# A change to a kernel

A Trainium2 kernel in raw Bass. Each change is traced through the code before it is run; then its result is given, and at the end why.

## The inputs

From the reference program:

~~~python
D_MODEL = 1024
BATCH = 1
SEQ = 1024
DEPTH = 1
DEC_BATCH = 8
DEC_SEQ = 4
PAST_LEN = 8192
PAGE_SIZE = 128
D_RG = D_MODEL
RG_BLOCKS = 8
RG_BLOCK_W = D_RG // RG_BLOCKS
RG_C = 8.0
CONV_W = 4
D_SSD = D_MODEL
SSD_HEAD_DIM = 64
SSD_HEADS = D_SSD // SSD_HEAD_DIM
SSD_GROUPS = 2
SSD_STATE = 128
SSD_CHUNK = 128
D_SSD_CONV = D_SSD + 2 * SSD_GROUPS * SSD_STATE
D_XA = D_MODEL
MEM_HEADS = 4
MEM_HEAD_DIM = D_XA // MEM_HEADS
N_MEM = 256
D_MIX = D_RG + D_SSD + D_XA
IN_SIZES = (D_RG, D_RG, D_SSD_CONV, D_SSD, SSD_HEADS, D_XA, D_XA)
D_IN = sum(IN_SIZES)
DEEPNORM_ALPHA = (2 * DEPTH) ** 0.25
DEEPNORM_BETA = (8 * DEPTH) ** -0.25
LN_EPS = 1e-5
RMS_EPS = 1e-5
kernel_name = 'hymba_style_rglru_ssd_memxattn_step'
~~~

The reference program's inputs, by name, type and shape:

~~~text
x_prompt: float32 [1, 1024, 1024]
x_sample: float32 [8, 4, 1024]
mem_prompt: float32 [1, 256, 1024]
state_rg_conv: float32 [1, 8, 3, 1024]
state_rg_h: float32 [1, 8, 1024]
state_ssd_conv: float32 [1, 8, 3, 1536]
state_ssd_h: float32 [1, 8, 16, 64, 128]
cache_mem_k: float32 [1, 8, 256, 4, 256]
cache_mem_v: float32 [1, 8, 256, 4, 256]
w_in: float32 [1, 1024, 6672]
rg_conv_w: float32 [1, 4, 1024]
rg_conv_b: float32 [1, 1024]
w_rg_a: float32 [1, 8, 128, 128]
b_rg_a: float32 [1, 1024]
w_rg_i: float32 [1, 8, 128, 128]
b_rg_i: float32 [1, 1024]
rg_lambda: float32 [1, 1024]
ssd_conv_w: float32 [1, 4, 1536]
ssd_conv_b: float32 [1, 1536]
ssd_dt_bias: float32 [1, 16]
ssd_a_log: float32 [1, 16]
ssd_d: float32 [1, 16]
ssd_norm_g: float32 [1, 1024]
w_mem_k: float32 [1, 1024, 1024]
w_mem_v: float32 [1, 1024, 1024]
w_out: float32 [1, 3072, 1024]
ln_g: float32 [1, 1024]
ln_b: float32 [1, 1024]
~~~

## The kernel

This version passes the check below. Parts that the changes do not touch are left out, as marked.

~~~python
from contextlib import ExitStack
import concourse.bass as bass
from concourse import mybir
import numpy as np
F32 = mybir.dt.float32
F32R = mybir.dt.float32r
ALU = mybir.AluOpType
ACT = mybir.ActivationFunctionType
AX = mybir.AxisListType
P = 128
D = 1024
NT = D // P
SEQ, NB, DS = 1024, 8, 4
ST = NB * DS
T = SEQ + ST
# ... lines 16 to 21 left out
NG, HG, HD, NS = 2, 8, 64, 128
NH = NG * HG
Q = 128
NC = SEQ // Q
# ... lines 26 to 30 left out
RAW, SLOTS = 3, 3
D_BCAST, D_TURN = 10, 13
STEPS = 2 * NC + NG
AHEAD = SLOTS - 1
PARTS = 4
U_RG = 0
U_ORG = U_RG + 2 * NT
U_XBC = U_ORG + 8
# ... lines 39 to 56 left out
IN_SHAPES = dict(
    xT=(P, NT, T), memT=(P, NT, NM), w_stream=(UNITS, P, UNIT), w_dt=(P, NT, NH),
    rg_par=(P, NT, 8), rg_state=(P, NT, NB * K1), rg_h0=(P, NT, NB), w_rg=(NT, P, 2, P),
# ... lines 60 to 65 stand in the diff
    h_sample=(NB, P, D), mem_kT=(P, NT, NM), mem_v=(P, 2, D),
)
class Steps:
    def __init__(self, eng, sem):
        self.eng, self.sem, self.n = eng, sem, 0
    def did(self, ins):
        ins.then_inc(self.sem, 1)
        self.n += 1
    def settle(self):
        self.eng.wait_ge(self.sem, self.n)
# ... lines 76 to 79 left out
def hybrid_step(nc, A, O):
    with ExitStack() as top:
        def sem(name):
            return top.enter_context(nc.semaphore(name))
        def sb(stack, name, shape, dt=F32):
            return stack.enter_context(nc.sbuf_tensor(name, shape, dt))
# ... lines 86 to 98 left out
        mix = sb(top, "mix", [P, NT, T])
        wraw = sb(top, "wraw", [P, RAW, UNIT])
        whi = sb(top, "whi", [P, SLOTS, UNIT], F32R)
        wlo = sb(top, "wlo", [P, SLOTS, UNIT], F32R)
        ident = sb(top, "ident", [P, P])
# ... lines 104 to 109 stand in the diff
        cg = top.enter_context(ExitStack())
        s_acs = sb(cg, "s_acs", [P, T], F32R)
        s_tok = sb(cg, "s_tok", [P, NTT, 48])
        s_dec = sb(cg, "s_dec", [P, 16, NH])
        s_sel = sb(cg, "s_sel", [P, NH, HD], F32R)
        s_nsel = sb(cg, "s_nsel", [P, NH], F32R)
# ... lines 116 to 140 left out
        with ExitStack() as c:
            d_ts = sb(c, "d_ts", [48, T])
            d_da = sb(c, "d_da", [NH, T])
            d_acum = sb(c, "d_acum", [NH, T])
            d_keep = sb(c, "d_keep", [NH, Q + ST])
            d_al = sb(c, "d_al", [NH, 16])
            d_el = sb(c, "d_el", [NH, 16])
            d_lw = sb(c, "d_lw", [NH, T])
            d_dg = d_lw[:, 0:16 * NH].rearrange("p (a b) -> p a b", b=NH)
            d_ones = d_lw[:, 16 * NH:16 * NH + P]
# ... lines 151 to 175 stand in the diff
        e_xd3 = whi[0:3 * ST, free, :].rearrange("p (g c) -> p g c", g=NG)
        e_bt3 = wlo[0:3 * ST, free, 0:NG * NS].rearrange("p (g n) -> p g n", g=NG)
# ... lines 178 to 209 left out
        unit_landed = [sem(f"unit_landed{i}") for i in range(RAW)]
# ... lines 211 to 237 left out
        dw_in, d_in = sem("dw_in"), sem("d_in")
        d_hi, d_lo = sem("d_hi"), sem("d_lo")
# ... lines 240 to 244 left out
        k_turned = sem("k_turned")
        k_seg, k_bcast = sem("k_seg"), sem("k_bcast")
# ... lines 247 to 252 stand in the diff
        e_hi, e_lo = sem("e_hi"), sem("e_lo")
        e_b, e_hm = sem("e_b"), sem("e_hm")
# ... lines 255 to 322 left out
        def _(sp):
            loaded = [0]
            def load_units(upto):
                first, loaded[0] = loaded[0], max(loaded[0], upto)
                for n in range(first, upto):
                    if n >= RAW:
                        sp.wait_ge(*split_ready(n - RAW))
                    sp.dma_start(wraw[:, n % RAW, :], A["w_stream"][n]).then_inc(unit_landed[n % RAW], 16)
            sp.dma_start(mix[:, 0, :], A["xT"][:, 0, :]).then_inc(x_in[0], 16)
            load_units(1)
            for k in range(1, NT):
                sp.dma_start(mix[:, k, :], A["xT"][:, k, :]).then_inc(x_in[k], 16)
            load_units(2)
            sp.dma_start(r_par[:], A["rg_par"]).then_inc(rpar_in, 16)
            sp.dma_start(r_state[:], A["rg_state"]).then_inc(rpar_in, 16)
            sp.dma_start(r_h0[:], A["rg_h0"]).then_inc(rpar_in, 16)
            sp.dma_start(ident[:], A["c_ident"]).then_inc(ident_in, 16)
            for dst, src in ((d_w[:], A["w_dt"].rearrange("p k h -> p (k h)")), (d_hp[:, 0:2], A["head_par"]),
                             (s_cp[:], A["chan_par"]), (s_bat[:], A["c_batch"]), (c_par[:], A["ssd_par"]),
                             (c_state[:], A["ssd_state"])):
                sp.dma_start(dst, src).then_inc(dw_in, 16)
            load_units(RAW)
            for i in range(NT):
                if i >= 2:
                    sp.wait_ge(rg_gates, 6 * (i - 1))
                sp.dma_start(r_w[:, i % 2, :], A["w_rg"][i].rearrange("p a c -> p (a c)")).then_inc(rw_in[i % 2], 16)
                load_units(2 * i + 2 + RAW)
            load_units(U_ORG + AHEAD)
            enter_after(sp, "R")
# ... lines 352 to 359 stand in the diff
            for n in range(U_Z + AHEAD - RAW, U_Z + AHEAD):
                sp.wait_ge(*split_ready(n))
            def load_state(b):
                sp.dma_start(e_h[:, b % 2, :], A["h0T"][b]).then_inc(hs_in[b % 2], 16)
            def store_state(b):
                sp.wait_ge(e_hd, NG * (b + 1))
                sp.dma_start(O["h_sample"][b], e_h[:, b % 2, :]).then_inc(hs_out[b % 2], 16)
            load_state(0)
            load_state(1)
            for b in range(2, NB):
                store_state(b - 2)
                sp.wait_ge(hs_out[b % 2], 16 * (b // 2))
# ... lines 372 to 374 left out
            sp.wait_ge(k_hd, 2 * NC)
            sp.dma_start(O["h_prompt"], k_h[:]).then_inc(stored, 16)
            enter_after(sp, "K")
            sp.dma_start(m_raw, A["memT"]).then_inc(m_in, 16)
            for i in range(2):
                sp.wait_ge(hs_out[i], 16 * NB // 2)
            load_units(U_OSSD + AHEAD)
            sp.wait_ge(kt_evac, NT)
            sp.dma_start(O["mem_kT"], kT[:]).then_inc(stored, 16)
            sp.wait_ge(v_evac, 2)
            sp.dma_start(O["mem_v"], vm[:]).then_inc(stored, 16)
            load_units(U_Q + AHEAD)
            enter_after(sp, "O1")
            def load_cache(n):
                if n >= 2:
                    sp.wait_ge(b_used, n - 1)
                src = A["cache_k"][n] if n < NB else A["cache_v"][n - NB]
                sp.dma_start(b_kv[:, n % 2, :], src.rearrange("p a c -> p (a c)")).then_inc(b_in[n % 2], 16)
# ... lines 393 to 401 left out
            for i, (c0, w) in enumerate(LN_COLS):
                for n, obs in ln_pieces(i):
                    sp.wait_ge(ln_y, n + 1)
                    sp.dma_start(O["y"][:, obs, c0:c0 + w], o_res[:, obs, c0:c0 + w]).then_inc(y_out, 16)
            sp.wait_ge(stored, 96)
            sp.wait_ge(y_out, 16 * sum(LN_PIECES))
        @block.gpsimd
        def _(pool):
            def lo_units(a, b):
                for n in range(a, b):
# ... lines 412 to 414 left out
                    nc.gpsimd.tensor_tensor(lo_of(n), wraw[:, n % RAW, :], hi_of(n).bitcast(F32),
                                            ALU.subtract).then_inc(lo_done, 1)
            nc.gpsimd.memset(ones[:], 1.0).then_inc(const_set, 1)
            nc.gpsimd.memset(eps[:], EPS).then_inc(const_set, 1)
            nc.gpsimd.memset(s_acs[:].bitcast(F32), 0.0).then_inc(const_set, 1)
# ... lines 420 to 423 left out
            gtt = nc.gpsimd.tensor_tensor
            def decayed_x(e):
                q, tt = step_shape(e)
                g = e % 2
                pool.wait_ge(k_xt, e + 1)
                if e >= 4:
                    pool.wait_ge(k_st, e - 3)
# ... lines 431 to 433 left out
            def decay_state(h, col, g, done):
                hv = h.rearrange("p (h d) -> p h d", h=HG)
                gtt(hv, hv, s_dec[:, col, HG * g:HG * g + HG].unsqueeze(2).to_broadcast([P, HG, HD]),
                    ALU.mult).then_inc(done, 1)
            def decay_prompt_state(e):
                g = e % 2
# ... lines 440 to 445 stand in the diff
            for e in range(STEPS):
                if e >= 2:
# ... lines 448 to 452 left out
                    gtt(e_bm[:, e % 2, :], e_bt3[:, g, :].bitcast(F32), s_bat[:, b:b + 1].to_broadcast([3 * ST, NS]),
                        ALU.mult).then_inc(e_b, 1)
                    pool.wait_ge(k_turned, e + 1)
# ... lines 456 to 464 stand in the diff
                    pool.wait_ge(z_sqd, k + 1)
                    if k % 4 > 1:
                        pool.wait_ge(z_ssd, k - 1 - k // 4)
                    nc.gpsimd.tensor_tensor(z_ss[:, k // 4, :], z_ss[:, k // 4, :], z_sq[:], ALU.add).then_inc(z_ssd, 1)
            lo_units(U_OSSD + AHEAD, UNITS)
            for i, (c0, w) in enumerate(LN_COLS):
                for ob in range(1, NT - (i == LN_LAST)):
# ... lines 472 to 474 left out
                    gtt(o_acc[:, i, 0:w], o_acc[:, i, 0:w] if ob > 1 else o_res[:, 0, c0:c0 + w], o_res[:, ob, c0:c0 + w],
                        ALU.add).then_inc(ln_acc, 1)
        @block.tensor
        def _(pe):
            mm = nc.tensor.matmul
# ... lines 480 to 547 left out
            def out_normalised(turn_samples):
# ... lines 549 to 566 left out
                def sums(i):
                    w = LN_COLS[i][1]
                    pe.wait_ge(ln_acc, (NT - 1) * i + NT - 1)
                    mm(bank[:, 6, 0:w], ones[:], o_acc[:, i, 0:w], start=True, stop=True).then_inc(ln_mean, 1)
                def squares(i):
                    w = LN_COLS[i][1]
                    pe.wait_ge(ln_sq, i + 1)
                    mm(bank[:, 7, 0:w], ones[:], o_sq[:, 0, 0:w], start=True, stop=True).then_inc(ln_var, 1)
# ... lines 575 to 593 left out
                mm(bank[:, 6, 0:w], ones[:], o_res[:, NT - 1, c0:c0 + w], start=False, stop=True).then_inc(ln_mean, 1)
# ... lines 595 to 640 left out
            def before_scan(e):
                q, tt = step_shape(e)
                g = e % 2
                tk = slice(tt * P, tt * P + q)
                mask = s_maskr if e >= 2 else s_smaskr
                if e == 0:
                    pe.wait_ge(proj_evac, 3 * (NT + 1 + XBC))
# ... lines 648 to 655 stand in the diff
                for t in range(4):
                    nc.tensor.transpose(bank[0:q, 0, t * P:(t + 1) * P], mix[:, 4 * g + t, tk], ident[:])
                    if e >= 2:
                        mm(bank[:, 1, 2 * P + t * DS:2 * P + (t + 1) * DS],
                           e_h[:, b % 2, 512 * g + t * P:512 * g + (t + 1) * P],
                           bc[:, 2 + g, SEQ + DS * b:SEQ + DS * (b + 1)], start=True, stop=True)
                nc.tensor.transpose(bank[0:q, 1, 0:P], bc[:, g, tk], ident[:])
                mm(bank[0:q, 1, P:P + q], bc[:, g, tk], bc[:, 2 + g, tk], start=True, stop=True).then_inc(k_turned, 1)
                if e:
                    pe.wait_ge(k_exp, e)
                banks = 1 if q < Q else 2
                hn = HG // banks
# ... lines 668 to 673 stand in the diff
                    mm(o, s_acs[:, tk], s_nsel[:, h0:h0 + hn].unsqueeze(2).to_broadcast([P, hn, q]),
                       start=False, stop=False, skip_group_check=True)
                    last = mm(o, identr[0:q, 0:q], mask[0:q, 0:q].unsqueeze(1).to_broadcast([q, hn, q]),
                              start=False, stop=True, skip_group_check=True)
# ... lines 678 to 685 left out
                if e >= 2:
# ... lines 687 to 689 left out
                    mm(bank[:, 6, :], e_bm[:, e % 2, :], e_xd3[:, g, :], start=True, stop=True).then_inc(e_st, 1)
            def finish_step(e):
                q, tt = step_shape(e)
                g = e % 2
                if e:
                    pe.wait_ge(k_yd, e)
                if e >= 2:
                    pe.wait_ge(*((k_hd, e - 3) if e >= 4 else (k_zero, 1)))
                    for t in range(4):
                        mm(bank[:, 4, t * Q:(t + 1) * Q], k_h[:, (4 * g + t) * P:(4 * g + t + 1) * P],
                           bc[:, 2 + g, tt * P:tt * P + Q], start=True, stop=True)
                pe.wait_ge(k_m, e + 1)
# ... lines 702 to 712 stand in the diff
            for e in range(STEPS):
                before_scan(e)
                if e:
                    finish_step(e - 1)
            finish_step(STEPS - 1)
# ... lines 718 to 745 left out
            for k in range(NT):
                def bank_free(c):
                    if k == 0:
                        pe.wait_ge(*((k_yd, STEPS) if c else (k_exp, STEPS)))
# ... lines 750 to 814 left out
            pe.wait_ge(a_od, NC)
# ... lines 816 to 847 left out
        def _(act):
# ... lines 849 to 851 left out
            def hi_units(upto):
                for n in range(his[0], min(upto, UNITS)):
                    act.wait_ge(unit_landed[n % RAW], 16 * (n // RAW + 1))
                    if n >= SLOTS:
                        act.wait_ge(*((proj_ready, 3 * (J_XG + NT)) if n >= U_OXA + SLOTS else unit_used(n - SLOTS)))
                    fn(hi_of(n), wraw[:, n % RAW, :], ACT.Copy).then_inc(hi_done, 1)
                his[0] = max(his[0], min(upto, UNITS))
            def evac(j, c, dst):
                act.wait_ge(proj_ready, 3 * j + c + 1)
                fn(dst[:, CW * c:CW * c + CW], bank[:, 3 * (j % 2) + c, 0:CW], ACT.Copy).then_inc(proj_evac, 1)
            def evac_padded(j, c, dst):
                act.wait_ge(proj_ready, 3 * j + c + 1)
                src = bank[:, 3 * (j % 2) + c, 0:CW]
                if c < 2:
                    fn(dst[:, K1 + CW * c:K1 + CW * c + CW], src, ACT.Copy).then_inc(proj_evac, 1)
                else:
                    fn(dst[:, K1 + CW * c:K1 + SEQ], src[:, 0:LP], ACT.Copy)
                    fn(padded_samples(dst)[:, :, K1:], src[:, LP:CW].rearrange("p (b i) -> p b i", i=DS),
                       ACT.Copy).then_inc(proj_evac, 1)
            def gate_thirds(j, dst):
                for c in range(3):
                    act.wait_ge(proj_ready, 3 * j + c + 1)
                    fn(dst[:, CW * c:CW * c + CW], bank[:, 3 * (j % 2) + c, 0:CW], ACT.Tanh, scale=0.5).then_inc(gate_tanh, 1)
# ... lines 875 to 880 left out
            def mix_hi_part(s, k, cols=slice(0, T)):
                fn(o_mh[s][:, mix_tile(s, k), cols], mix[:, k, cols], ACT.Copy).then_inc(mix_hi, 1)
            def load_part(n):
# ... lines 884 to 889 left out
                act.dma_start(o_part[s][:, n % PARTS, :], (scratch if s else A["xT"])[:, ob, cols]).then_inc(
# ... lines 891 to 904 left out
            for k in range(NT):
                act.wait_ge(x_in[k], 16)
                fn(xh[:, k, :], mix[:, k, :], ACT.Copy).then_inc(x_hi, 1)
# ... lines 908 to 911 left out
            fn(d_wh[:], d_w[:], ACT.Copy).then_inc(d_hi, 1)
# ... lines 913 to 915 left out
            fn(identr[:], ident[:], ACT.Copy).then_inc(ident_r, 1)
            act.wait_ge(rpar_ready, 1)
            for i in range(NT):
# ... lines 919 to 937 left out
                fn(r_t[:, cols], r_th[:, cols], ACT.Tanh, scale=cp, bias=cp).then_inc(rg_decay, 1)
# ... lines 939 to 942 left out
                fn(r_xpad[:, cols], r_t[:, cols], ACT.Sqrt, scale=-0.25).then_inc(rg_root, 1)
            end_phase(act, "R")
            def ssd_prelude(q):
                if q == -1:
                    act.wait_ge(d_zero, 1)
                    act.wait_ge(dw_in, 96)
                    for c in range(3):
                        act.wait_ge(proj_ready, 3 * J_DT + c + 1)
# ... lines 951 to 957 stand in the diff
                    own.did(fn(s_nsel[:], d_c3[:], ACT.Copy, scale=-1.0))
                    own.did(fn(d_hp[:, 2:3], d_hp[:, 1:2], ACT.Exp))
                if q == 1:
                    softplus_exp(1, d_da[:])
                if q == 2:
                    softplus_log(1, d_acum[:], d_lw[:])
# ... lines 964 to 969 stand in the diff
                if q == 8:
                    act.wait_ge(d_rows, 1)
# ... lines 972 to 975 left out
                mix_hi_part(0, k)
            ssd_prelude(-1)
# ... lines 978 to 984 stand in the diff
                    evac_padded(J_XBC + k, c, c_xpad)
                hi_units(min(U_XBC + k + SLOTS + 1, U_Z + AHEAD))
                for i, cols in enumerate(conv_parts(k)):
# ... lines 988 to 990 left out
                    cols = slice(K1 + cols.start, K1 + cols.stop)
                    fn(c_t[:, cols], c_y[:, k % 2, cols], ACT.Tanh).then_inc(c_tanh, 1)
# ... lines 993 to 1000 stand in the diff
                    fn(k_L[:, e % 2].rearrange("p (a h) i -> p a (h i)", a=2), bank[:, 2:4, :], ACT.Exp).then_inc(k_exp, 1)
                else:
# ... lines 1003 to 1011 stand in the diff
                    fn(e_bt3[0:ST, e, :], e_bt[:, e, :], ACT.Copy)
                    fn(e_bt3[ST:2 * ST, e, :], e_bt[:, e, :], ACT.Copy)
                    act.wait_ge(k_dec, e + 1)
                    xd = e_xd[:, e].rearrange("p h d -> p (h d)")
                    fn(e_xd3[0:ST, e, :], xd, ACT.Copy)
                    fn(e_xd3[2 * ST:3 * ST, e, :], xd, ACT.Copy).then_inc(e_hi, 1)
# ... lines 1018 to 1020 left out
            def deviations(g):
                for c in range(3):
                    act.wait_ge(z_sum, 3 * g + c + 1)
                    fn(z_ss[:, g, CW * c:CW * c + CW], bank[:, 3 * ((J_Z + 5 + 3 * g) % 2) + c, 0:CW], ACT.Sqrt,
                       scale=1.0 / (4 * P), bias=eps[:, 0:1]).then_inc(z_std, 1)
# ... lines 1026 to 1028 left out
            for k in range(NT):
                if k:
                    act.wait_ge(gate_mixed, NT + k)
                if k == 0:
                    act.wait_ge(m_in, 16)
                    for h in (0, 4):
                        fn(m_h[:, h:h + 4, :], m_raw[:, h:h + 4, :], ACT.Copy).then_inc(m_hid, 1)
# ... lines 1036 to 1042 left out
                fn(z_sq[:] if k % 4 else z_ss[:, k // 4, :], mix[:, k, :], ACT.Square).then_inc(z_sqd, 1)
                if k == 4:
                    deviations(0)
                for i in range(2):
                    if k < 4:
                        act.wait_ge(kt_ready, 2 * k + i + 1)
                        fn(kT[:, 2 * k + i, :], bank[:, 6 + i, 0:NM], ACT.Copy).then_inc(kt_evac, 1)
# ... lines 1050 to 1077 left out
            for t in range(NC):
# ... lines 1079 to 1085 left out
                fn(a_pt[:].rearrange("p (a b) i -> p a (b i)", a=2), bank[:, 2:4, :], ACT.Copy).then_inc(a_te, 1)
            act.wait_ge(b_m, 1)
            fn(b_p[:], bank[:, 6, 0:NM], ACT.Exp, scale=MD ** -0.5, bias=b_mx[:, 0:1], accum_out=b_sm[:, 0:1]).then_inc(b_e, 1)
            for k in range(NT):
# ... lines 1090 to 1093 left out
                if k == 0:
                    act.wait_ge(stored, 96)
                    act.wait_ge(b_t, 1)
                    fn(b_q[:].rearrange("p t (b j) -> p t b j", j=ST + DS)[:, :, :, 0:DS],
                       bank[:, 7, 0:NT * ST].rearrange("p (t b j) -> p t b j", b=NB, j=DS), ACT.Copy).then_inc(b_te, 1)
# ... lines 1099 to 1103 left out
            fn(o_mh2[:, :, SEQ:T], mix[:, :, SEQ:T], ACT.Copy).then_inc(mix_hi, 1)
            end_phase(act, "X")
            act.dma_start(o_ln[:], A["ln"]).then_inc(ln_in, 16)
# ... lines 1107 to 1109 left out
            for i, (c0, w) in enumerate(LN_COLS):
# ... lines 1111 to 1116 left out
                fn(o_dev[:, 0:w], bank[:, 7, 0:w], ACT.Sqrt, scale=1.0 / D, bias=eps[:, 0:1]).then_inc(ln_std, 1)
# ... lines 1118 to 1125 left out
        def _(dve):
            own = Steps(dve, dve_step)
            tt_, ts_, stt = nc.vector.tensor_tensor, nc.vector.tensor_scalar, nc.vector.scalar_tensor_tensor
            copy = nc.vector.tensor_copy
            def softplus_begin(z, e):
                stt(e, z, -1.0, z, ALU.mult, ALU.min).then_inc(sp_dve, 1)
            def softplus_add(turn, e, w):
                dve.wait_ge(sp_act, 2 * turn + 1)
                ts_(w, e, 1.0, None, ALU.add).then_inc(sp_dve, 1)
# ... lines 1135 to 1165 left out
            def lo_unit(n):
                dve.wait_ge(hi_done, n + 1)
                tt_(wlo[:, n % SLOTS, :], wraw[:, n % RAW, :], whi[:, n % SLOTS, :].bitcast(F32),
                    ALU.subtract).then_inc(lo_dve, 1)
            def mix_lo_part(s, k, cols=slice(0, T)):
                dve.wait_ge(mix_hi, NT * s + k + 1)
                tt_(ml[:, k, cols], mix[:, k, cols], o_mh[s][:, mix_tile(s, k), cols].bitcast(F32),
                    ALU.subtract).then_inc(mix_lo, 1)
            def out_steps(s, after_step=lambda q: None):
                n0 = 3 * NT * s
                for q in range(3 * NT):
# ... lines 1177 to 1179 left out
                    part = o_part[s][:, n % PARTS, :]
                    stt(part, part, 1.0 if s else ALPHA, bank[:, 3 * ((q // 3 + 1) % 2) + q % 3, 0:CW], ALU.mult,
                        ALU.add).then_inc(out_added, 1)
                    after_step(q)
            for k in range(NT):
                dve.wait_ge(x_hi, k + 1)
                tt_(xl[:, k, :], mix[:, k, :], xh[:, k, :].bitcast(F32), ALU.subtract).then_inc(x_lo, 1)
                if k in (0, NT - 1):
                    lo_unit(k // (NT - 1))
            dve.wait_ge(d_hi, 1)
            tt_(d_wl[:], d_w[:], d_wh[:].bitcast(F32), ALU.subtract).then_inc(d_lo, 1)
# ... lines 1191 to 1201 left out
            for i in range(NT):
# ... lines 1203 to 1215 left out
                stt(r_t[:, cols], r_xpad[:, cols], 1.0, r_t[:, cols], ALU.add, ALU.mult).then_inc(rg_s, 1)
# ... lines 1217 to 1231 left out
            def ssd_prelude(q):
# ... lines 1233 to 1236 left out
                elif q == 1:
                    softplus_add(1, d_da[:], d_acum[:])
                elif q == 3:
                    softplus_end(1, d_ts[0:NH, :], d_da[:], d_acum[:], d_lw[:], d_ts[0:NH, :])
                elif q == 4:
                    own.did(nc.vector.memset(d_ones, 1.0))
# ... lines 1243 to 1249 stand in the diff
                        nc.vector.tensor_tensor_scan(d_acum[:, k * P:k * P + m], keep, d_da[:, k * P:k * P + m], 0.0,
                                                     ALU.mult, ALU.add).then_inc(d_acum_ready, 1)
                    dve.wait_ge(d_acum_ready, NTT)
                    own.did(copy(d_al[:, 0:NC], d_acum[:, 0:SEQ].rearrange(r, i=Q)[:, :, Q - 1]))
                    own.settle()
                    copy(d_al[:, NC:16], sample(d_acum)[:, :, DS - 1]).then_inc(d_last, 1)
                elif q == 7:
                    dve.wait_ge(d_last, 1)
                    for cols, al, i in ((slice(0, SEQ), d_al[:, 0:NC], Q), (slice(SEQ, T), d_al[:, NC:16], DS)):
                        last = tt_(d_da[:, cols].rearrange(r, i=i), al.unsqueeze(2).to_broadcast([NH, 8, i]),
                                   d_acum[:, cols].rearrange(r, i=i), ALU.subtract)
                        if i == Q:
                            own.did(last)
# ... lines 1263 to 1269 stand in the diff
                        d_el[:].unsqueeze(2).to_broadcast([NH, 16, NH]), ALU.mult).then_inc(d_diag, 1)
                elif q == D_BCAST + 2:
                    dve.wait_ge(d_bcast, 1)
                    copy(s_dec[:].rearrange("p a b -> p (a b)"), bank[:, 7, 0:16 * NH]).then_inc(d_free, 1)
                elif q == D_TURN + 1:
                    dve.wait_ge(d_turned, 1)
                    own.did(copy(s_tok[:, 0:NC, :].rearrange("p a b -> p (a b)"), bank[:, 7, 0:NC * 48]))
# ... lines 1277 to 1284 left out
            def finish_xbc(k, i=0):
# ... lines 1286 to 1288 left out
                part = conv_parts(k)[i]
# ... lines 1290 to 1295 left out
            for k in range(XBC):
# ... lines 1297 to 1303 left out
                for i, part in enumerate(parts):
                    dve.wait_ge(proj_evac, 3 * (NT + 1 + k) + (3 if part.stop == CV else 2))
# ... lines 1306 to 1315 left out
            def decays(e):
                q, tt = step_shape(e)
                g = e % 2
                dve.wait_ge(k_turned, e + 1)
                if e >= 2:
                    dve.wait_ge(k_y, e - 1)
                    dve.wait_ge(k_dec, e - 1)
                if e >= 4:
# ... lines 1324 to 1338 stand in the diff
                    h = e_h[:, b % 2, 512 * g:512 * g + 512]
                    tt_(h, h, bank[:, 6, :], ALU.add).then_inc(e_hd, 1)
                dve.wait_ge(k_exp, e + 1)
                L = step_decays(e)
                tt_(L, L, bank[0:q, 1, P:P + q].unsqueeze(1).to_broadcast([q, HG, q]), ALU.mult).then_inc(k_m, 1)
            def finish_step(e):
                q, tt = step_shape(e)
                g = e % 2
                dve.wait_ge(k_y, e + 1)
# ... lines 1348 to 1364 stand in the diff
                    h = k_h[:, 512 * g:512 * g + 512]
                    tt_(h, h, bank[:, 6, :], ALU.add).then_inc(k_hd, 1)
            def split_sample_step(e):
                dve.wait_ge(e_hi, e + 1)
                own.did(tt_(e_bt3[2 * ST:3 * ST, e, :], e_bt[:, e, :], e_bt3[0:ST, e, :].bitcast(F32), ALU.subtract))
                tt_(e_xd3[ST:2 * ST, e, :], e_xd[:, e].rearrange("p h d -> p (h d)"), e_xd3[0:ST, e, :].bitcast(F32),
                    ALU.subtract).then_inc(e_lo, 1)
            for e in range(STEPS):
                decays(e)
                if e:
                    finish_step(e - 1)
# ... lines 1376 to 1381 stand in the diff
                own.did(nc.vector.reciprocal(z_ss[:, g, :], z_ss[:, g, :]))
                own.settle()
            def scaled(k):
                stt(mix[:, k, :], mix[:, k, :], s_cp[:, k, 1:2], z_ss[:, k // 4, :], ALU.mult, ALU.mult).then_inc(z_g, 1)
            for k in range(NT):
                if k == 0:
                    dve.wait_ge(stored, 64)
                    for h in (0, 4):
                        dve.wait_ge(m_hid, h // 4 + 1)
                        tt_(m_l[:, h:h + 4, :], m_raw[:, h:h + 4, :], m_h[:, h:h + 4, :].bitcast(F32),
                            ALU.subtract).then_inc(m_lod, 1)
                gate_thirds(J_Z + k, NT + k, z_t)
                stt(mix[:, k, :], mix[:, k, :], 0.5, z_t[:], ALU.mult, ALU.mult).then_inc(gate_mixed, 1)
# ... lines 1395 to 1412 left out
            copy(b_q[:].rearrange("p t (b j) -> p t b j", j=ST + DS)[:, :, :, 0:DS],
                 mix[:, :, SEQ:T].rearrange("p t (b i) -> p t b i", i=DS)).then_inc(b_q_ready, 1)
# ... lines 1415 to 1423 left out
            for t in range(NC):
# ... lines 1425 to 1431 left out
                tt_(a_p, a_p, a_sm[:, t % 2, :].unsqueeze(2).to_broadcast([P, MH, NM]), ALU.mult).then_inc(a_n, 1)
# ... lines 1433 to 1441 left out
            for k in range(NT):
                if k == NT - 1:
                    dve.wait_ge(b_used, 2 * NB)
                    copy(b_o[:], bank[:, 6, 0:MD]).then_inc(b_out, 1)
                gate_thirds(J_XG + k, 2 * NT + k, a_row, b_g[:, k, :])
                stt(mix[:, k, 0:SEQ], mix[:, k, 0:SEQ], 0.5, a_row[:, 0:SEQ], ALU.mult, ALU.mult).then_inc(gate_mixed, 1)
# ... lines 1448 to 1460 left out
            tt_(ml[:, :, SEQ:T], mix[:, :, SEQ:T], o_mh2[:, :, SEQ:T].bitcast(F32), ALU.subtract).then_inc(mix_lo, 1)
# ... lines 1462 to 1464 left out
            def centre(i, p):
# ... lines 1466 to 1469 left out
                stt(res, all_rows(bank[:, 6, 0:w], obs), -1.0 / D, res, ALU.mult, ALU.add).then_inc(ln_off, 1)
# ... lines 1471 to 1484 left out
            def normalise(i, p):
# ... lines 1486 to 1488 left out
                tt_(res, res, all_rows(o_dev[:, 0:w], obs), ALU.mult).then_inc(ln_norm, 1)
            for i, (c0, w) in enumerate(LN_COLS):
                dve.wait_ge(res_in[i], 16)
                for ob in range(NT):
# ... lines 1493 to 1495 left out
                    tt_(row, row, bank[:, (n + 3) % 6, 0:w], ALU.add).then_inc(out_added, 1)
# ... lines 1497 to 1514 left out
def lay_out(i):
# ... lines 1516 to 1542 left out
    return dict(
# ... lines 1544 to 1552 left out
        head_par=np.stack([i["ssd_dt_bias"][0], i["ssd_a_log"][0]], axis=1),
        chan_par=tiles_of_channels(np.stack([np.repeat(i["ssd_d"][0], HD), i["ssd_norm_g"][0]])),
        h0T=i["state_ssd_h"][0].reshape(NB, D, NS).transpose(0, 2, 1),
        cache_k=i["cache_mem_k"][0].reshape(NB, NM, NT, P).transpose(0, 3, 2, 1),
        cache_v=i["cache_mem_v"][0].reshape(NB, 2, P, D).transpose(0, 2, 1, 3),
# ... lines 1558 to 1563 stand in the diff
    from concourse import bacc
    from concourse.bass_utils import run_bass_kernel_spmd
    nc = bacc.Bacc("TRN2", target_bir_lowering=False, num_devices=1)
    arrays = {k: np.ascontiguousarray(v) for k, v in lay_out({k: np.asarray(v) for k, v in inputs.items()}).items()}
    A = {k: nc.dram_tensor(f"in_{k}", s, F32, kind="ExternalInput").ap() for k, s in IN_SHAPES.items()}
    O = {k: nc.dram_tensor(f"out_{k}", s, F32, kind="ExternalOutput").ap() for k, s in OUT_SHAPES.items()}
# ... lines 1570 to 1584 left out
~~~

## The check

Each version is built for the chip and then run in the instruction-level simulator with its race detector on. The run must end, and the outputs must be finite and agree with the reference within bounds. A version can fail by a data race, a semaphore race, a deadlock, NaN or inf, wrong values, a read of memory that it has not written, or a refusal by the build. The simulator fills memory that was never written with NaN and refuses most reads of bytes that still belong to an earlier tile.

## Change 1, to the kernel above

~~~diff
--- before.py
+++ after.py
@@ -60,6 +60,7 @@
     ssd_par=(P, XBC, 5), ssd_state=(P, XBC, NB * K1), head_par=(NH, 2), chan_par=(P, NT, 2),
     h0T=(NB, P, D), cache_k=(NB, P, NT, NM), cache_v=(NB, P, 2, D), ln=(P, NT, 2),
     c_ident=(P, P), c_mask=(P, P), c_smask=(ST, ST), c_sel=(P, NH), c_keep=(NH, Q + ST), c_batch=(3 * ST, NB),
+    c_chunk=(P, NC),
 )
 OUT_SHAPES = dict(
     y=(P, NT, T), rg_edge=(P, NT, 27), rg_last=(P, NT, 9), ssd_edge=(P, XBC, 27), h_prompt=(P, D),
@@ -104,6 +105,7 @@
         identr = sb(top, "identr", [P, P], F32R)
         bank = top.enter_context(nc.psum_tensor("bank", [P, 8, 512], F32))
         scratch = nc.dram_tensor("partial", [P, NT, T], F32, kind="Internal").ap()
+        acum_rows = nc.dram_tensor("acum_rows", [2, NH, SEQ], F32, kind="Internal").ap()
         s_cp = sb(top, "s_cp", [P, NT, 2])
         ones = sb(top, "ones", [P, P])
         eps = sb(top, "eps", [P, 1])
@@ -151,25 +153,29 @@
             d_c1 = sb(c, "d_c1", [P, P])
             d_c2 = sb(c, "d_c2", [ST, ST])
             d_c3 = sb(c, "d_c3", [P, NH])
+            d_c4 = sb(c, "d_c4", [P, NC])
             o_part0 = sb(c, "o_part0", [P, PARTS, CW])
             o_mh0 = sb(c, "o_mh0", [P, NT, T], F32R)
         with ExitStack() as cs:
             bc = sb(cs, "bc", [P, 4, T])
+            k_n = sb(cs, "k_n", [P, NG, 2, 4 * Q], F32R)
             with ExitStack() as c:
                 c_t = sb(c, "c_t", [P, PADW + 1])
+                k_nr = sb(c, "k_nr", [P, NG, 2, 4 * Q])
                 c_edge = sb(c, "c_edge", [P, XBC, 27])
                 c_y = sb(c, "c_y", [P, 2, PADW + 1])
                 c_xpad = sb(c, "c_xpad", [P, PADW + 1])
             k_h = sb(cs, "k_h", [P, D])
             k_L = sb(cs, "k_L", [P, 2, HG, Q])
-            k_EA = sb(cs, "k_EA", [P, 4, Q])
+            k_EA = sb(cs, "k_EA", [P, 2, 4, Q])
+            k_sk = sb(cs, "k_sk", [P, 2, 4, Q])
             k_xs = sb(cs, "k_xs", [P, 2, HG, HD])
             k_xd = sb(cs, "k_xd", [P, 2, HG, HD])
             k_bt = sb(cs, "k_bt", [P, 2, Q])
             e_EA = sb(cs, "e_EA", [P, NG, 4, ST])
             e_bt = sb(cs, "e_bt", [ST, NG, NS])
             e_bm = sb(cs, "e_bm", [3 * ST, 2, NS], F32R)
-            e_y = sb(cs, "e_y", [P, 4, DS])
+            e_y = sb(cs, "e_y", [P, 2, 4, DS])
         e_h = wraw[:, 0:2, :]
         e_xd = wraw[0:ST, 2, :].rearrange("p (g h d) -> p g h d", g=NG, h=HG)
         free = (U_Z + AHEAD) % SLOTS
@@ -247,6 +253,9 @@
         k_y, k_st = sem("k_y"), sem("k_st")
         k_exp, k_ea = sem("k_exp"), sem("k_ea")
         k_zero = sem("k_zero")
+        d_low, rows_out, chunk_in, k_fill, k_rows = sem("d_low"), sem("rows_out"), sem("chunk_in"), sem("k_fill"), sem("k_rows")
+        k_btc, k_skip, k_out = sem("k_btc"), sem("k_skip"), sem("k_out")
+        e_yd, e_ya = sem("e_yd"), sem("e_ya")
         k_xt, k_m = sem("k_xt"), sem("k_m")
         k_yd, k_hd = sem("k_yd"), sem("k_hd")
         k_dec, k_hm = sem("k_dec"), sem("k_hm")
@@ -352,8 +361,23 @@
             sp.dma_start(O["rg_edge"], r_edge[:]).then_inc(stored, 16)
             sp.dma_start(O["rg_last"], r_last[:]).then_inc(stored, 16)
             for dst, src in ((d_keep[:], A["c_keep"]), (d_c1[:], A["c_mask"]), (d_c2[:], A["c_smask"]),
-                             (d_c3[:], A["c_sel"])):
+                             (d_c3[:], A["c_sel"]), (d_c4[:], A["c_chunk"])):
                 sp.dma_start(dst, src).then_inc(d_in, 16)
+            load_units(U_XBC + RAW)
+            sp.wait_ge(d_hi, 2)
+            sp.wait_ge(d_low, 1)
+            for part in range(2):
+                sp.dma_start(acum_rows[part], s_acs[32 * part:32 * part + NH, 0:SEQ].bitcast(F32)).then_inc(rows_out, 16)
+            load_units(U_XBC + RAW + 1)
+            sp.wait_ge(rows_out, 32)
+            sp.wait_ge(k_fill, 1)
+            for part in range(2):
+                for a in range(2):
+                    r = 64 + 2 * NC * part + NC * a
+                    for g in range(NG):
+                        rows = acum_rows[part, HG * g + a:HG * g + HG:2, :].rearrange("t (c i) -> c t i", i=Q)
+                        sp.dma_start(k_nr[r:r + NC, g, a, :].rearrange("c (t i) -> c t i", i=Q),
+                                     rows).then_inc(chunk_in, 16)
             load_units(U_Z + AHEAD)
             sp.wait_ge(c_edges, 1)
             sp.dma_start(O["ssd_edge"], c_edge[:]).then_inc(stored, 16)
@@ -440,6 +464,18 @@
                 pool.wait_ge(k_y, e + 1)
                 pool.wait_ge(*((k_hd, e - 3) if e >= 4 else (k_zero, 1)))
                 decay_state(k_h[:, 512 * g:512 * g + 512], (e - 2) // 2, g, k_hm)
+            def add_sample_y(e):
+                b, g = (e - 2) // 2, e % 2
+                pool.wait_ge(e_yd, e - 1)
+                if b == 0:
+                    pool.wait_ge(k_yd, g + 1)
+                y = mix[:, 4 * g:4 * g + 4, SEQ + DS * b:SEQ + DS * (b + 1)]
+                gtt(y, y, e_y[:, e % 2], ALU.add).then_inc(e_ya, 1)
+            def add_skip(e):
+                g, tt = e % 2, (e - 2) // 2
+                pool.wait_ge(k_skip, e - 1)
+                pool.wait_ge(k_yd, e + 1)
+                gtt(mix[:, 4 * g:4 * g + 4, tt * P:tt * P + Q], k_EA[:, e % 2], k_sk[:, e % 2], ALU.add).then_inc(k_out, 1)
             enter_after(pool, "C")
             nc.gpsimd.memset(k_h[:], 0.0).then_inc(k_zero, 1)
             pool.wait_ge(*split_ready(U_Z + AHEAD - 1))
@@ -456,9 +492,13 @@
                     pool.wait_ge(hs_in[b % 2], 16 * (b // 2 + 1))
                     decay_state(e_h[:, b % 2, 512 * g:512 * g + 512], NC + b, g, e_hm)
                 decayed_x(e)
+                if e >= 2:
+                    add_sample_y(e)
                 if e > 2:
                     decay_prompt_state(e - 1)
+                    add_skip(e - 1)
             decay_prompt_state(STEPS - 1)
+            add_skip(STEPS - 1)
             for k in range(NT):
                 lo_units(U_Z + AHEAD + 3 * k, U_Z + AHEAD + 3 * k + 3)
                 if k % 4:
@@ -648,8 +688,12 @@
                     pe.wait_ge(c_out, XBC - 1)
                 else:
                     pe.wait_ge(k_m, e)
+                if e >= 3:
+                    pe.wait_ge(k_btc, e - 2)
                 if e == 1:
                     enter_after(pe, "C")
+                if e == 2:
+                    pe.wait_ge(k_rows, 1)
                 b = (e - 2) // 2
                 if e >= 2:
                     pe.wait_ge(hs_in[b % 2], 16 * (b // 2 + 1))
@@ -668,6 +712,11 @@
                 for b in range(banks):
                     h0 = HG * g + hn * b
                     o = bank[0:q, 2 + b, 0:hn * q]
+                    if e >= 2:
+                        mm(o, s_acs[:, tk], k_n[:, g, b, :], start=True, stop=False, skip_group_check=True)
+                        last = mm(o, identr[:], mask[:].unsqueeze(1).to_broadcast([q, hn, q]),
+                                  start=False, stop=True, skip_group_check=True)
+                        continue
                     for h in range(hn):
                         mm(bank[0:q, 2 + b, h * q:(h + 1) * q], s_sel[:, h0 + h, 0:1].to_broadcast([P, q]),
                            s_acs[:, tk], start=(h == 0), stop=False, skip_group_check=True)
@@ -702,11 +751,13 @@
                 decayed = step_decays(e)
                 for h in range(HG):
                     r = HD * (h % 2)
-                    last = mm(bank[r:r + HD, 5, (h // 2) * q:(h // 2 + 1) * q], k_xs[0:q, g, h, :], decayed[:, h, :],
+                    last = mm(bank[r:r + HD, 5, (h // 2) * q:(h // 2 + 1) * q], k_xs[0:q, g, h, :],
+                              decayed[:, h if e < 2 else 4 * (h % 2) + h // 2, :],
                               start=True, stop=True)
                 last.then_inc(k_y, 1)
                 if e >= 2:
                     pe.wait_ge(k_dec, e + 1)
+                    pe.wait_ge(k_btc, e - 1)
                     pe.wait_ge(*((e_hd, e) if e < STEPS - 1 else (k_hd, e - 2)))
                     mm(bank[:, 6, :], k_bt[:, g, :], k_xd[:, g].rearrange("p h d -> p (h d)"),
                        start=True, stop=True).then_inc(k_st, 1)
@@ -951,7 +1002,7 @@
                         fn(d_ts[0:NH, CW * c:CW * c + CW], bank[0:NH, 3 * (J_DT % 2) + c, 0:CW], ACT.Identity,
                            bias=d_hp[:, 0:1]).then_inc(proj_evac, 1)
                 if q == 0:
-                    act.wait_ge(d_in, 64)
+                    act.wait_ge(d_in, 80)
                     own.did(fn(s_maskr[:], d_c1[:], ACT.Copy))
                     own.did(fn(s_smaskr[:], d_c2[:], ACT.Copy))
                     own.did(fn(s_sel[:], d_c3[:].unsqueeze(2).to_broadcast([P, NH, HD]), ACT.Copy))
@@ -964,6 +1015,8 @@
                 if q == 7:
                     act.wait_ge(d_acum_ready, NC + 1)
                     act.wait_ge(const_set, 3)
+                    own.did(fn(s_acs[64:96, 0:SEQ].rearrange("p (c i) -> p c i", i=Q),
+                               d_c4[64:96, :].unsqueeze(2).to_broadcast([32, NC, Q]), ACT.Copy))
                     fn(s_acs[0:NH, :], d_acum[:], ACT.Copy).then_inc(d_hi, 1)
                     act.wait_ge(d_last, 1)
                     fn(d_el[:], d_al[:], ACT.Exp).then_inc(d_exp, 1)
@@ -978,7 +1031,16 @@
             hi_units(U_ORG + SLOTS)
             out_steps(0, U_ORG, U_Z + AHEAD, ssd_prelude)
             end_phase(act, "O0")
+            for g in range(NG):
+                for a in range(2):
+                    last = fn(k_n[:, g, a, :].rearrange("p (t i) -> p t i", i=Q),
+                              s_nsel[:, HG * g + a:HG * g + HG:2].bitcast(F32).unsqueeze(2).to_broadcast([P, 4, Q]), ACT.Copy)
+            fn(k_nr[64:96].rearrange("p g a c -> p (g a c)"),
+               s_nsel[64:96, 0:1].bitcast(F32).to_broadcast([32, 8 * NG * Q]), ACT.Copy).then_inc(k_fill, 1)
             for k in range(XBC):
+                if k == 3:
+                    act.wait_ge(chunk_in, 16 * 8)
+                    fn(k_n[64:96], k_nr[64:96], ACT.Copy).then_inc(k_rows, 1)
                 if k:
                     act.wait_ge(c_conv, k)
                 for c in range(3):
@@ -993,8 +1055,20 @@
             end_phase(act, "C")
             for e in range(STEPS):
                 q, _ = step_shape(e)
+                g = e % 2
                 if e == 0:
                     act.wait_ge(stored, 48)
+                if e >= 2:
+                    if e >= 4:
+                        act.wait_ge(k_out, e - 3)
+                    for t in range(4):
+                        tk = slice(P * ((e - 2) // 2), P * ((e - 2) // 2) + P)
+                        last = fn(k_sk[:, g, t, :], mix[:, 4 * g + t, tk], ACT.Copy, scale=s_cp[:, 4 * g + t, 0:1])
+                    last.then_inc(k_skip, 1)
+                    act.wait_ge(k_turned, e + 1)
+                    if e >= 4:
+                        act.wait_ge(k_st, e - 3)
+                    fn(k_bt[:, g, :], bank[:, 1, 0:P], ACT.Copy).then_inc(k_btc, 1)
                 act.wait_ge(k_seg, e + 1)
                 if e >= 2:
                     act.wait_ge(k_y, e - 1)
@@ -1003,9 +1077,7 @@
                     fn(step_decays(e), bank[0:ST, 2, 0:HG * ST].rearrange("p (h i) -> p h i", h=HG),
                        ACT.Exp).then_inc(k_exp, 1)
                 act.wait_ge(k_bcast, e + 1)
-                if e >= 3:
-                    act.wait_ge(k_yd, e)
-                fn(k_EA[:] if e >= 2 else e_EA[:, e], bank[:, 7, 0:4 * q].rearrange("p (t i) -> p t i", t=4),
+                fn(k_EA[:, g] if e >= 2 else e_EA[:, e], bank[:, 7, 0:4 * q].rearrange("p (t i) -> p t i", t=4),
                    ACT.Exp).then_inc(k_ea, 1)
                 if e < 2:
                     act.wait_ge(k_m, e + 1)
@@ -1243,7 +1315,7 @@
                     own.did(ts_(d_da[:], d_ts[0:NH, :], d_hp[:, 2:3], -1.0, ALU.mult, ALU.mult))
                     own.settle()
                 elif q == 6:
-                    dve.wait_ge(d_in, 64)
+                    dve.wait_ge(d_in, 80)
                     for k in range(NTT):
                         m = min(P, T - k * P)
                         keep = d_keep[:, 0:Q] if k < NC else d_keep[:, Q:Q + ST]
@@ -1263,7 +1335,7 @@
                     last.then_inc(d_rows, 1)
                     dve.wait_ge(d_hi, 2)
                     dve.wait_ge(const_set, 3)
-                    own.did(tt_(s_acs[32:48, :], d_acum[:], s_acs[0:NH, :].bitcast(F32), ALU.subtract))
+                    tt_(s_acs[32:48, :], d_acum[:], s_acs[0:NH, :].bitcast(F32), ALU.subtract).then_inc(d_low, 1)
                     dve.wait_ge(d_exp, 1)
                     dve.wait_ge(ident_in, 16)
                     tt_(d_dg, ident[0:NH, 0:NH].unsqueeze(1).to_broadcast([NH, 16, NH]),
@@ -1324,15 +1396,15 @@
                     dve.wait_ge(k_st, e - 3)
                 tt_(k_xs[0:q, g], bank[0:q, 0, :].rearrange("p (h d) -> p h d", h=HG),
                     s_tok[0:q, tt, HG * g:HG * g + HG].unsqueeze(2).to_broadcast([q, HG, HD]), ALU.mult).then_inc(k_xt, 1)
-                own.did(copy(k_bt[:, g, :] if e >= 2 else e_bt[:, g, :], bank[0:q, 1, 0:P]))
+                if e < 2:
+                    own.did(copy(e_bt[:, g, :], bank[0:q, 1, 0:P]))
                 if e >= 2:
                     b = (e - 2) // 2
                     mine = slice(b * DS, (b + 1) * DS)
-                    own.did(tt_(e_y[:], e_EA[:, g, :, mine], bank[:, 1, 2 * P:2 * P + 4 * DS].rearrange(
-                        "p (t i) -> p t i", t=4), ALU.mult))
-                    own.settle()
-                    y = mix[:, 4 * g:4 * g + 4, SEQ:T][:, :, mine]
-                    own.did(tt_(y, y, e_y[:], ALU.add))
+                    if e >= 4:
+                        dve.wait_ge(e_ya, e - 3)
+                    tt_(e_y[:, g], e_EA[:, g, :, mine], bank[:, 1, 2 * P:2 * P + 4 * DS].rearrange(
+                        "p (t i) -> p t i", t=4), ALU.mult).then_inc(e_yd, 1)
                 if e >= 2:
                     dve.wait_ge(e_st, e - 1)
                     dve.wait_ge(e_hm, e - 1)
@@ -1348,17 +1420,16 @@
                 within = bank[:, 5, 0:4 * q].rearrange("p (t i) -> p t i", t=4)
                 if e >= 2:
                     dve.wait_ge(k_ea, e + 1)
-                    own.did(tt_(k_EA[:], k_EA[:], bank[:, 4, :].rearrange("p (t i) -> p t i", t=4), ALU.mult))
+                    own.did(tt_(k_EA[:, g], k_EA[:, g], bank[:, 4, :].rearrange("p (t i) -> p t i", t=4), ALU.mult))
                     own.settle()
-                    own.did(tt_(k_EA[:], k_EA[:], within, ALU.add))
-                    own.settle()
-                    within = k_EA
-                for t in range(4):
+                    tt_(k_EA[:, g], k_EA[:, g], within, ALU.add).then_inc(k_yd, 1)
+                for t in range(4 if e < 2 else 0):
                     x = mix[:, 4 * g + t, tt * P:tt * P + q]
                     last = stt(x, x, s_cp[:, 4 * g + t, 0:1], within[:, t, :], ALU.mult, ALU.add)
                     if t < 3:
                         own.did(last)
-                last.then_inc(k_yd, 1)
+                    else:
+                        last.then_inc(k_yd, 1)
                 if e >= 2:
                     dve.wait_ge(k_st, e - 1)
                     dve.wait_ge(k_hm, e - 1)
@@ -1376,6 +1447,8 @@
                 if 1 <= e <= 2:
                     split_sample_step(e - 1)
             finish_step(STEPS - 1)
+            dve.wait_ge(k_out, 2 * NC)
+            dve.wait_ge(e_ya, 2 * NC)
             end_phase(dve, "K")
             def inverse_rms(g):
                 dve.wait_ge(z_std, 3 * g + 3)
@@ -1558,6 +1631,7 @@
         ln=tiles_of_channels(np.concatenate([i["ln_g"], i["ln_b"]])),
         c_ident=np.eye(P, dtype=f), c_mask=np.where(upper, f(0), f(-1e30)),
         c_smask=np.where(upper[0:ST, 0:ST] & same, f(0), f(-1e30)), c_sel=sel, c_keep=keep,
+        c_chunk=np.concatenate([np.zeros((64, NC), f), np.tile(np.eye(NC, dtype=f), (4, 1)), np.zeros((32, NC), f)]),
         c_batch=np.tile(np.arange(ST)[:, None] // DS == np.arange(NB)[None, :], (3, 1)).astype(f),
     )
 def kernel(**inputs):
~~~

### Trace

1. Hunks in order.
 - `c_chunk` (P, NC) becomes an input; `acum_rows` becomes an internal DRAM tensor.
 - SBUF gains `d_c4`, `k_n`, `k_nr`, `k_sk`; `k_EA` and `e_y` gain two slots.
 - New semaphores: `d_low`, `rows_out`, `chunk_in`, `k_fill`, `k_rows`, `k_btc`, `k_skip`, `k_out`, `e_yd`, `e_ya`.
 - SP loads a fifth constant, stores `s_acs` rows, reads them back into `k_nr`.
 - Pool gains `add_sample_y` and `add_skip`.
 - PE waits on `k_btc` and `k_rows`; banks 2 and 3 get one wide matmul plus the mask for e >= 2; the head index into `decayed` is permuted.
 - ACT fills `s_acs[64:96]`, `k_n`, `k_nr`, and writes `k_sk`, `k_bt`, `k_EA[:, g]`.
 - DVE waits `d_in` 80, signals `d_low`, drops the `k_bt` copy and the `mix` updates of prompt steps, and waits on `k_out` and `e_ya` at the end. `c_chunk` is built on the host.

2. Does the wide matmul give the same numbers? `r = 64 + 2 * NC * part + NC * a` gives rows 64, 72, 80, 88, eight each, ending at 96. For g=1, a=1 the source heads are 9, 11, 13, 15, viewed as c=8, t=4, i=128, matching the destination. `c_chunk` repeats `np.eye(NC)` in rows 64..95, so chunk c selects row c of each group. Fill rows for the other `a` stay at minus the selector's row value. With hi and lo rows added, the sum is acum_i of head 8g+a+2t. The remaining `k_n` rows subtract acum_j. The selector's construction is left out; the result needs it to be zero at rows 64..95, and a 16-head hi/lo selector at rows 0 and 32 fits that.

3. Is the head order consistent? Bank 2 holds even heads and bank 3 odd, copied to `k_L` as indices 0..3 and 4..7. `4 * (h % 2) + h // 2` sends h=5 to 6: odd bank, t=2, head 5. The multiplication by bank 1 is the same for every head. Sample steps keep `h`, and their `s_acs` columns keep zeros in rows 64..95 because only `0:SEQ` is filled.

4. Operands: `k_n[:, g, b, :]` is 512 columns, one bank, with `start=True` covering the whole bank. Both matmul operands are F32R, written by ACT copies or the DVE subtraction, in `s_acs` over Pool's memset to zero. Reading DRAM back needs no cast, since `k_nr` and `acum_rows` are F32. ACT starts at partition 64, 32 rows.

5. DMA chain. `d_in`: five transfers, 80, in both waits. `d_hi` 2 follows the `s_acs[0:NH]` copy; `d_low` follows the lo rows. SP then waits `rows_out` 32 for two stores, and `k_fill` 1. Eight reads make `chunk_in` 128, which ACT's `16 * 8` matches. Every wait is for the full total, so shared increments are harmless.

6. Can SP's new waits starve ACT? Before waiting on `k_fill`, SP loads through `U_XBC + RAW + 1`, that is units up to U_XBC+3. ACT at k=0 asks for `U_XBC + k + SLOTS + 1` = U_XBC+4 exclusive, the same units. `k_fill` precedes that loop, and ACT stops for `chunk_in` only at k=3, after SP is free to issue. No cycle.

7. Memory under the fills. `k_n` and `k_nr` come right after `bc`, so they may share bytes with `o_part0` and `o_mh0` if both stacks start at one base. ACT writes them straight after `end_phase(act, "O0")`. What that call waits for, and whether stores from `o_part0` have ended, is in left-out lines; no fault can be shown from the printed ones. The total space cannot be formed: the printed K scope is 16,896 + 8,192 + 32,896 = 57,984 bytes, close to the 57,824 of the O0 scope.

8. Slot reuse. `k_out` after `add_skip(e)` equals e-1. ACT at e=4 waits 1, which is `add_skip(2)`, the last reader of slot 0 of both `k_sk` and `k_EA`; at e=17 it waits 14, for step 15. That wait replaces the removed `k_yd` one. `e_ya` at e=4 waits 1, for step 2. `k_bt`: ACT at e=4 waits `k_st` 1, step 2's matmul; PE's `k_btc, e - 1` in `finish_step(2)` asks for 1. Before rewriting bank 1 at e=3, PE waits `k_btc` 1, step 2's copy, plus `k_m` 3 from DVE.

9. Is `mix` ordered? ACT reads a chunk for `k_sk` and signals `k_skip`; `add_skip` waits for it and for `k_yd` e+1, which follows `k_y` and so PE's transposes. Sample columns: `k_yd` 1 or 2 at b=0 is DVE's write for that g; later b use other columns. `k_yd` no longer implies that `mix` is finished, but DVE waits `k_out` 16 and `e_ya` 16 before ending K. Steps 2..17 produce exactly 16 of each.

10. Deadlock over the pipeline, e=3: Pool waits `e_yd` 2 and `k_yd` 2, then `k_y` 3, then `k_yd` 3. DVE sets `e_yd` 2 in `decays(3)` after `finish_step(1)` gave `k_yd` 2. `finish_step(2)` gives `k_yd` 3 before waiting for `k_hm`, and Pool issues that state decay before `add_skip(2)`. ACT at e=4 needs `k_out` 1, reached in Pool's trip 3. At the end `add_skip(17)` waits `k_yd` 18, given in the last `finish_step`. Progress holds.

11. Does the bank 1 handover collide? After `k_turned` e+1, ACT reads `bank[:, 1, 0:P]` while DVE may read `bank[:, 1, 2 * P:2 * P + 4 * DS]` for `e_y`. Nothing orders the two; DVE's later bank 1 read follows `k_exp`, hence ACT's copy. PSUM in the Trainium skill says a ScalarE read and a VectorE read on one bank and quadrant collide on the chip. Both are reads of disjoint columns, so no bytes are raced; whether the simulator's detector also reports read against read is not shown by the printed lines. This stays open as the main danger.

12. Same-engine hazards: in DVE's `finish_step`, the multiply into `k_EA` is settled before the add, and the add carries `k_yd`. `e_bt` is still written by DVE for e < 2, with ACT waiting `k_m`.

13. Weighing: values, counts and slot reuse close, and no cycle was found. The riskiest new access is ACT's bank 1 copy beside DVE's read: against PE it is closed by `pe.wait_ge(k_btc, e - 2)`, against DVE it is an unordered pair of reads that would be a bank conflict if the detector counts reads. The hidden phase barrier comes second. The forecast is a pass, with a PSUM bank conflict as the leading alternative.

Verdict before the run: it passes the check (chance of passing: 60 in 100).

### Result

The version failed with a data race.

~~~text
PsumBankConflict: PSUM bank conflict (core 0): DVE READ(bank) and the earlier Activation READ(bank) both use PSUM bank 1, partitions 0-31, and nothing orders them: the earlier instruction is Activation instruction #340 and engine DVE is only synchronized with Activation instructions through #330.
Prior Instruction I-9194 : ACT Activation wait:S[k_turned]>=3 out=[dt.float32@k_bt_set:[[256, 128], [1, 128]]] in=[dt.float32@bank_set+512:[[4096, 128], [1, 128]], 0, 1, 0] func=ActivationFunctionType.Copy  update:S[k_btc]++1
Current Instruction I-10771 : DVE TensorTensor out=[dt.float32@e_y_set:[[32, 128], [1, 16]]] in=[dt.float32@e_EA_set:[[256, 128], [32, 4], [1, 4]], dt.float32@bank_set+768:[[4096, 128], [1, 16]]] op=AluOpType.mult  update:S[e_yd]++1
~~~

## Trying a fix

Step 11 found this pair. `S[k_turned]>=3` puts the Activation copy at e=2; its `bank_set+512` is bank 1, columns 0 to 127. The DVE read at `bank_set+768` is columns 256 to 271. DVE must wait for that step's `k_btc`, value e-1, before the `e_y` product.

~~~diff
--- before.py
+++ after.py
@@ -1404,4 +1404,5 @@
                     if e >= 4:
                         dve.wait_ge(e_ya, e - 3)
+                    dve.wait_ge(k_btc, e - 1)
                     tt_(e_y[:, g], e_EA[:, g, :, mine], bank[:, 1, 2 * P:2 * P + 4 * DS].rearrange(
                         "p (t i) -> p t i", t=4), ALU.mult).then_inc(e_yd, 1)
~~~

Step e's copy makes `k_btc` e-1, so both DVE reads of bank 1 now follow it, and PE's next write follows `k_m`. The copy needs only `k_out` e-3, `k_st` e-3 and `k_turned` e+1, none of which needs step e's `e_yd`, so no cycle appears. DVE already waits for the later `k_exp` in the same step. The remaining risk is a second fault behind this one, in the phase barrier or the values; a pass is more likely. Chance of passing: 82 in 100.

The patched version passed the check.

The run confirms that one DVE wait on `k_btc` is enough for the check to pass; the patched version was not run on a chip. The patch cures the fault and keeps the whole change. It gives up the overlap of ACT's copy with the `e_y` product. The try's "DVE must wait" is too strong: by the printed lines `act.wait_ge(e_yd, e - 1)` before the copy would order the pair as well, which no run tested.

## Why change 1 failed

The deciding rule is in the PSUM page of the Trainium skill: two engines on one bank and quadrant at once collide, a ScalarE read with a VectorE read included, at any columns. Before the change DVE issued both the `k_bt` copy and the `e_y` multiply, so this rule, which is between two engines, did not apply to them. The page measures that pairing raising `PSUM_COLLISION` on every execute when the streams overlap, and colliding readers mostly get wrong data.

The trace in hindsight. Step 11 found the exact pair, wrote "Nothing orders the two", and cited the page's collision. Its "Both are reads of disjoint columns, so no bytes are raced" is true of the bytes, but the step left open whether the detector reports read against read. That doubt was no ground for a pass, since the rule it cited already names the pair as a collision. In the printed lines of the change only PE waits on `k_btc`, and DVE's wait on `k_exp` comes after the `e_y` multiply. Step 13 still ranked the open pair below a pass.

Step 7's shared bytes of `k_n` and `k_nr` were not the fault; the patched version keeps those lines and passed in the simulator. The step's "come right after `bc`" is false of `k_nr`: in the printed lines `c_t` stands between `k_n` and `k_nr`.

To carry over. When a PSUM read moves to another engine, list every read or write of that bank and quadrant by another engine and find what orders the two, a direct wait or a chain of waits; disjoint columns and read-only access do not excuse its absence.
